# A change to a kernel

A Trainium2 kernel in raw Bass. Each change is traced through the code before it is run; then its result is given, and at the end why.

## The inputs

From the reference program:

~~~python
D_MODEL = 1024
BATCH = 1
SEQ = 256
DEPTH = 1
D_MIX = D_MODEL
HEAD_DIM = 64
D_RWKV = D_MIX // 2
D_NSA = D_MIX - D_RWKV
RWKV_HEADS = D_RWKV // HEAD_DIM
NSA_Q_HEADS = D_NSA // HEAD_DIM
NSA_KV_HEADS = 2
NSA_GROUP = NSA_Q_HEADS // NSA_KV_HEADS
D_KV = NSA_KV_HEADS * HEAD_DIM
LORA_W = 64
LORA_A = 64
LORA_G = 128
RWKV_SIZES = (D_RWKV, D_RWKV, D_RWKV, LORA_W, LORA_A, LORA_G)
N_RWKV_COLS = sum(RWKV_SIZES)
CMP_BLOCK = 32
CMP_STRIDE = 16
CMP_HIDDEN = 256
SEL_BLOCK = 64
SEL_TOPK = 16
WINDOW = 512
Q_BLOCK = 128
NSA_SIZES = (D_NSA, D_KV, D_KV, D_KV, D_KV, D_KV, D_KV, 3 * NSA_Q_HEADS)
N_NSA_COLS = sum(NSA_SIZES)
N_IN = N_RWKV_COLS + N_NSA_COLS
D_FF = -(-8 * D_MODEL // (3 * 256)) * 256
NORM_EPS = 1e-6
GN_EPS = 64e-5
NEG = -1e30
BIG = 1e30
DEPTH_2 = 2
EPS = 1e-6
BLOCK_Q = 128
D_FF_2 = 2816
GLA_HEADS = 4
GLA_DK = 64
GLA_DV = 128
GLA_GATE_RANK = 16
GLA_GATE_NORMALIZER = 16.0
GLA_CHUNK = 64
FOX_HEADS = 8
FOX_DH = 64
DSA_HEADS = 16
DSA_DH = 64
def setup_inputs(seed=0):
    out = dict(first_inputs(seed))
    for name, value in second_inputs(seed + 1).items():
        if name != "x":
            out[name + "_2"] = value
    return out
def setup_inputs(seed=0):
    import zlib
    import numpy as np
    out = dict(_drawn_inputs(seed))
    spreads = {}
    factors = {'rwkv_k_k': 2.725,
     'rwkv_lnx_w': 2.933,
     'rwkv_lnx_b': 4.095,
     'nsa_pe_k': 5.528,
     'gla_b_gate_2': 5.475,
     'gla_norm_g_2': 3.893,
     'mla_kv_norm_g_2': 8.0,
     'final_norm_g_2': 2.73}
    for name, (base, spread) in spreads.items():
        noise = np.random.default_rng([zlib.crc32(name.encode()), seed]).standard_normal(out[name].shape)
        drawn = base * np.exp(spread * noise) if base else spread * noise
        out[name] = __import__('jax').numpy.asarray(drawn.astype(out[name].dtype))
    for name, factor in factors.items():
        out[name] = (out[name] * factor).astype(out[name].dtype)
    return out
~~~

## The kernel

This version passes the check below. Parts that the changes do not touch are left out, as marked.

~~~python
from contextlib import ExitStack
import numpy as np
import concourse.bass as bass
from concourse import mybir
F32 = mybir.dt.float32
F32R = mybir.dt.float32r
U8 = mybir.dt.uint8
ALU = mybir.AluOpType
ACT = mybir.ActivationFunctionType
AX = mybir.AxisListType
P = 128
T, D = 256, 1024
TT, KC = T // P, D // P
F = 2816
FC = F // P
HD = 64
# ... lines 17 to 63 left out
def build(nc, x_in, wstream, gains, consts_in, masks_in, scratch, out):
    ctx = ExitStack()
    with ctx:
        at = {}
        def sb(name, shape, dt=F32):
            at[name] = nc.sbuf_base
            return ctx.enter_context(nc.sbuf_tensor(name, shape, dt))
        def over(name, shape, under, skip=0):
            return nc.alloc_sbuf_tensor_at(name, shape, F32R, offset=at[under] + 4 * skip)
        names = ("x0_loaded x1_loaded first_loaded consts_loaded masks_loaded masks_ready gain0 gain1 land0 land1 "
# ... lines 74 to 80 left out
                 "gates_ready gates_ps gate_tok S_ps max_ready p_ready pT_ps npT_ev pT_ev0 pT_ev1 o_ps o_ready oT_ps gk_ab gk_cs "
                 "gla_k go_ready f_ps gla_ready c_ss c_rs c_n c_ps c_ev w_ps w_ev dbias_ready idx_ps idx_relu idx_acc sel_ready t5_ps t5_sb t5_out "
# ... lines 83 to 98 left out
        ps = [ctx.enter_context(nc.psum_tensor(f"ps{i}", [P, 512], F32)) for i in range(8)]
# ... lines 100 to 115 left out
        w_h = {"even": [over(f"even_h{i}", [P, KC, 3 * P], "wk", o) for i, o in enumerate((17408, 9728))],
               "in": [over("in_h", [P, KC, 3 * P], "inh")] * 2,
               "odd": [over(f"odd_h{i}", [P, KC, 3 * P], "wk", o) for i, o in enumerate((4096, 9216))]}
# ... lines 119 to 121 left out
        wo_h = [over(f"out_h{i}", [P, SLOT], "wk", o) for i, o in enumerate((13312, 17408, 10240))]
# ... lines 123 to 155 left out
        qT = W(18432, 4, T)
# ... lines 157 to 170 left out
        vsw = misc[:, 768:1280].rearrange("p (t n) -> p t n", t=TT)
        hid = sb("hid", [P, 2, 160])
        hid_k, hid_v = hid[:, :, 0:32], hid[:, :, 32:160]
        kcT = sb("kcT", [P, 2, 16])
# ... lines 175 to 178 left out
        nSS, nPp, nPT = W(8192, 3, T), W(8960, 3, T), W(9728, 2, 2 * P)
# ... lines 180 to 191 left out
        def att_units(kind):
            units = []
            for t in range(TT):
                K, tk = P * (t + 1), slice(t * P, (t + 1) * P)
                if kind == "nsa":
                    for n, b in enumerate(BRANCHES):
                        grp = 3 * t + n
                        if b == 0:
# ... lines 200 to 210 stand in the diff
                        units.insert(2 * h + t, dict(
                            q=fqT[:, h // 2, tk], k=fkT[h // 4][:, h // 2 % 2, h % 2, 0:K], K=K, scale=1.0,
                            v=[evtok[:, kt, 512 + h * HD:512 + (h + 1) * HD] for kt in range(t + 1)],
# ... lines 214 to 223 stand in the diff
        evtok = W(4096, TT, 1024)
        gsm = W(6144, T)
        gz, gab, gmn, gcs = W(6400, 2, T), W(6912, 2, T), W(7424, 2, T), W(7936, 2, T)
        fz, fab, fmn = W(8448, T), W(8704, T), W(8960, T)
        fsum = W(9472, T)
        fsum_r = [over(f"fox_sum{i}", [P, T], "wk", 8704 + T * i) for i in range(2)]
        head_r = over("fox_head", [P, 8], "wk", 8448)
# ... lines 231 to 239 left out
        fSS = inh[:, 0:3 * T].rearrange("p (a n) -> p a n", a=3)
        fPp = inh[:, 2 * D:2 * D + 3 * T].rearrange("p (a n) -> p a n", a=3)
        fPT = [inh[:, 3 * T:4 * T], inh[:, 2 * D + 3 * T:2 * D + 4 * T]]
        oqT = W(0, 8, T)
        khT = [W(2048, 8, T), xn[:].rearrange("p t (c n) -> p (t c) n", n=T)]
        vh = [ffb[:].rearrange("p a n -> p (a n)"), misc[:, 0:1024]]
        odsa = W(8192, TT, 1024)
        qiT = W(8192, 4, T)
        wcol = W(12800, T)
        dbias = W(19456, 4, T)
        kiT = W(12288, 2, T)
# ... lines 251 to 260 left out
        USED = {"in": [{"col": [it[1]], "tok": [22, 23] if it[1] else []}.get(it[0], []) for it in IN_ITEMS],
                "even": [[] for _ in EVEN_ITEMS], "odd": [[] for _ in ODD_ITEMS]}
        LOOK = {"in": 3, "even": 6, "odd": 6}
        for n, it in enumerate(EVEN_ITEMS):
# ... lines 265 to 268 left out
        for n, it in enumerate(ODD_ITEMS):
            USED["odd"][n] = {"ki": [0], "ckv": [1, 2] if it[1] else [], "qi": [3 + it[1]], "q": [7 + it[1]]}.get(it[0], [])
# ... lines 271 to 274 left out
        UN = {k: att_units(k) for k in ("nsa", "fox", "dsa")}
        NSA_LAST = [i for i, a in enumerate(UN["nsa"]) if a["last"]]
        RESULTS = {"fox": len(NSA_LAST), "dsa": len(NSA_LAST) + 2}
        UB = {"nsa": 0, "fox": len(UN["nsa"]), "dsa": len(UN["nsa"]) + len(UN["fox"])}
# ... lines 279 to 283 left out
        for k, items in (("in", IN_ITEMS), ("even", EVEN_ITEMS), ("odd", ODD_ITEMS)):
            for n in range(len(items)):
                late = n - {"in": len(items), "even": EVEN_ITEMS.index(("col", 12)), "odd": ODD_ITEMS.index(("q", 4))}[k]
                bank = 4 + (late % 3 if late >= 0 else (IB[k] + n) % 4)
                BANK_BEFORE.append(max([q + 1 for q, o in enumerate(ITEM_BANK) if o == bank], default=0))
                ITEM_BANK.append(bank)
# ... lines 290 to 294 left out
        PIECES = [[(0, 1, 3, 0), 0, (1, 1, 6, 5), 1], [("heads", 4, 7, 7), ("heads", 6, 8, 7), None],
# ... lines 296 to 298 left out
        TN = {n: i for i, n in enumerate([0, 1, 3, 4, 5, 6, 7, 8])}
# ... lines 300 to 308 left out
        def xT_at(n, t, c):
            if t:
                return ps[c // 2][:, c % 2 * P:(c % 2 + 1) * P]
            return ps[{0: (6, 7), 4: (4, 7), 7: (4, 5)}.get(n, (5, 7))[c // 4]][:, c % 4 * P:(c % 4 + 1) * P]
        kind_slot = {"in": "w_in", "even": "even_in", "odd": "odd_in"}.get
        LOOPS = (FC - 6) // 4
        @block.sync
        def _(sp):
# ... lines 317 to 338 left out
            for n, (t, half) in enumerate(((0, 0), (0, 1), (1, 1))):
# ... lines 340 to 346 left out
        def _(pe):
            def land(i):
                pe.wait_ge(s[f"land{i % RING}"], 16 * (i // RING + 1))
            def mm(o, l, r, start=True, stop=True):
                return pe.matmul(o, l, r, start=start, stop=stop, skip_group_check=True)
# ... lines 352 to 387 left out
            def gate_up(j, between=None):
                for m in range(2):
                    if m and between:
                        between()
                    for k in range(KC):
                        for n, (a, b) in enumerate(PASSES):
# ... lines 394 to 418 left out
            def down_part(j, t, half, start, stop):
                for n, (a, b) in enumerate(PASSES):
# ... lines 421 to 486 left out
            def out_proj(o, b):
# ... lines 488 to 490 left out
                def part(c, t, half):
                    f = c % 3 * D + half * 512
                    for m, (a, p) in enumerate(PASSES):
# ... lines 494 to 516 left out
                for c in range(3 if o == 0 else 0, KC):
# ... lines 518 to 521 left out
                    elif o == 2 and c in (0, 4):
# ... lines 523 to 552 left out
            def col_split(kind, bank, blk, norm=None, between={}):
# ... lines 554 to 559 left out
                for k in range(KC):
                    if k in between:
                        between[k]()
                    for n, (a, b) in enumerate(PASSES):
# ... lines 564 to 566 left out
            def tok_split(kind, bank, blk, t, lo, hi):
                w = parts(kind, blk)
                for k in range(KC):
                    for n, (a, b) in enumerate(PASSES):
# ... lines 571 to 576 left out
            def w_in():
                b = BASE["w_in"]
                for n, it in enumerate(IN_ITEMS):
# ... lines 580 to 583 left out
                    elif it[0] in ("zw", "za", "g"):
# ... lines 585 to 589 left out
                    elif it[0] == "tok":
                        last = tok_split("in", bank, 23, it[1], P, 3 * P)
                    else:
                        pe.wait_ge(s["gate_lo"], 1)
                        for k in range(KC):
                            for m, (a, p) in enumerate(PASSES):
# ... lines 596 to 605 left out
                    if it == ("col", 11):
                        pe.wait_ge(s["kk_inv"], 1)
                        pe.wait_ge(s["masks_loaded"], 16)
                        for c in range(4):
                            r = slice(32 * c, 32 * c + 32)
# ... lines 611 to 627 left out
            def rwkv_A(p):
                t, c, k = p // 4, p % 4, p // 2
                tk = slice(t * P, (t + 1) * P)
# ... lines 631 to 636 left out
                rows_ = [slice(HD * h, HD * (h + 1)) for h in range(2)]
                for h, r in enumerate(rows_):
                    mm(ps[h][:, 0:256], bT[r, c, tk], arT[r, c, t, :])
                for h, r in enumerate(rows_):
                    mm(ps[h][:, 256:512], kT_[r, c, tk], arT[r, c, t, :]).then_inc(s["A_ps"], 1)
                if k and p % 2 == 0:
                    pe.wait_ge(s["M_ready"], k)
                for h, r in enumerate(rows_):
                    mm(ps[2 + h][:, p % 2 * P:(p % 2 + 1) * P], arT[r, c, t, 0:P], bT[r, c, tk]
                       ).then_inc(s["Mm_ps"], 1)
            def rwkv():
# ... lines 648 to 690 left out
                for t in range(TT):
# ... lines 692 to 720 left out
                    for c in (2, 3, 0, 1):
# ... lines 722 to 724 left out
                        for h in (2 * c, 2 * c + 1):
                            A, oh, hs = AA4[2 * t + h // 4], o[:, h % 2 * HD:(h % 2 + 1) * HD], slice(h * HD, (h + 1) * HD)
                            mm(oh, A[:, h % 4, 128:256], SA[:, hs], not t, False)
                            last = mm(oh, A[:, h % 4, 384:512], vtok[t][:, hs], False, True)
                        if c == 3:
                            last.then_inc(s["y_late"], 1)
                    last.then_inc(s["y_ps"], 1)
# ... lines 732 to 750 stand in the diff
                    if u == 0:
                        pe.wait_ge(s["gate_tok"], 1)
                        pe.wait_ge(s["cmp_ready"], 1)
                    if a["pos"] == 0 and a["grp"] >= 2:
                        pe.wait_ge(s["o_ready"], a["grp"] - 1)
                    o = ps[6 + a["grp"] % 2]
                    if a["cmp"]:
                        mm(o[:, :], nPT[:, u % 2, 0:P], Vbd.rearrange("p u n -> p (u n)")).then_inc(s["o_ps"], 1)
                    else:
                        for k in range(0, a["K"], P):
                            last = mm(o[:, a["pos"] * HD:(a["pos"] + 1) * HD], nPT[:, u % 2, k:k + P],
                                      a["v"][k // P], k == 0, k + P >= a["K"])
                        last.then_inc(s["o_ps"], 1)
                if 2 <= i < n + 2:
                    u, a = i - 2, units[i - 2]
                    pe.wait_ge(s["p_ready"], u + 1)
                    for k in range(0, a["K"], P):
# ... lines 768 to 821 left out
            def fox(i):
                units, b = UN["fox"], UB["fox"]
                n = len(units)
                if i < n:
                    u, a = b + i, units[i]
                    pe.wait_ge(s["item_ev"], IB["even"] + EVEN_ITEMS.index(("col", 13 + 2 * (i // 4))) + 1)
                    if i >= 2:
                        pe.wait_ge(s["max_ready"], u - 1)
# ... lines 830 to 833 left out
                    mm(ps[i % 2][:, 0:a["K"]], a["q"], a["k"]).then_inc(s["S_ps"], 1)
                if i >= 3:
                    u, a = b + i - 3, units[i - 3]
# ... lines 837 to 839 left out
                    for k in range(0, a["K"], P):
                        last = mm(ps[3][:, (i - 3) % 8 * HD:((i - 3) % 8 + 1) * HD], fPT[u % 2][:, k:k + P], a["v"][k // P],
                                  k == 0, k + P >= a["K"])
                    last.then_inc(s["o_ps"], 1)
                if 2 <= i < n + 2:
                    u, a = b + i - 2, units[i - 2]
                    pe.wait_ge(s["p_ready"], u + 1)
                    pe.wait_ge(s["npT_ev"], u)
                    for k in range(0, a["K"], P):
                        last = pe.transpose(ps[2][:, k:k + P], fPp[:, u % 3, k:k + P], ident)
                    last.then_inc(s["pT_ps"], 1)
            def dsa(i):
                units, b = UN["dsa"], UB["dsa"]
                n = len(units)
                if i < n:
                    u, a = b + i, units[i]
                    if i < 16:
                        pe.wait_ge(s["item_ev"], IB["odd"] + max(ODD_ITEMS.index((k, i // 2)) for k in ("q", "kh")) + 1)
# ... lines 858 to 866 stand in the diff
                    pe.wait_ge(s[f"pT_ev{u % 2}"], (u - b) // 2 + 1)
                    grp, pos = (i - lag) // 8, (i - lag) % 8
                    if i - lag in (16, 24):
                        pe.wait_ge(s["o_ready"], RESULTS["dsa"] + grp - 1)
                    for k in range(0, a["K"], P):
                        last = mm(ps[(3, 7)[grp % 2]][:, pos * HD:(pos + 1) * HD], fPT[u % 2][:, k:k + P],
                                  a["v"][k // P], k == 0, k + P >= a["K"])
                    last.then_inc(s["o_ps"], 1)
                if 2 <= i < n + 2:
                    u, a = b + i - 2, units[i - 2]
# ... lines 877 to 879 left out
                    for k in range(0, a["K"], P):
                        last = pe.transpose(ps[pT_bank(i - 2)][:, k:k + P], fPp[:, u % 3, k:k + P], ident)
                    last.then_inc(s["pT_ps"], 1)
            def even_in():
                b = BASE["even_in"]
                for n, it in enumerate(EVEN_ITEMS):
# ... lines 886 to 893 left out
                    elif it[0] == "gz":
# ... lines 895 to 897 left out
                    elif it[0] == "col":
# ... lines 899 to 920 left out
            def gla_A(t):
                tk = slice(t * P, (t + 1) * P)
                for h in range(4):
                    c, r = h // 2, HD * (h % 2)
                    last = mm(ps[h % 2][:, c * P:(c + 1) * P], gkd[r:r + HD, c, tk], gqd[r:r + HD, c, tk])
                last.then_inc(s["A_ps"], 1)
            def gla_y(t):
                tk = slice(t * P, (t + 1) * P)
# ... lines 929 to 932 left out
                for h in range(4):
                    o = ps[3][:, h * P:(h + 1) * P]
                    if t:
                        mm(o, gqd[:, h // 2, tk], gS[:, h // 2, (h % 2) * P:(h % 2 + 1) * P], True, False)
# ... lines 937 to 950 left out
                        last = mm(ps[2][:, c * 256:(c + 1) * 256], gkt[:, c, :],
                                  evtok[:, 0, c * 256:(c + 1) * 256])
                    last.then_inc(s["s_ps"], 1)
                    gla_A(1)
                if stage == 2:
                    gla_y(1)
            def odd_in():
# ... lines 958 to 970 stand in the diff
                    if it[0] == "ki":
                        last = col_split("odd", bank, 0, 7)
                    elif it[0] == "qi":
                        blk = it[1]
                        last = col_split("odd", bank, 3 + blk)
# ... lines 976 to 982 stand in the diff
                    elif it[0] == "ckv":
                        last = tok_split("odd", bank, 2, it[1], P, 3 * P)
                    elif it[0] == "small":
                        pe.wait_ge(s["small_lo"], 2)
                        for k in range(KC):
                            for m, (a, p) in enumerate(PASSES):
                                last = mm(bank[0:8, 0:T], w_osmall[a][:, 8 * k:8 * k + 8], uT_r[p][:, k, :],
                                          k == 0 and m == 0, k == KC - 1 and m == 2)
                    elif it[0] == "kh":
# ... lines 992 to 1055 left out
        def _(act):
            cnt = {}
            def A(ins, name="a_step", n=1):
                cnt[name] = cnt.get(name, 0) + n
                ins.then_inc(s[name], n)
                act.wait_ge(s[name], cnt[name])
            def squares(n):
# ... lines 1063 to 1065 left out
                for i, (t, lo, hi) in enumerate(parts):
                    if n == 0:
                        act.wait_ge(s[f"x{t}_loaded"], 16)
                    elif n == 3:
# ... lines 1070 to 1072 left out
                    A(act.activation(xn[:, 0, lo:hi], (xg2 if n == 3 else x)[:, t, lo:hi], ACT.Square, scale=D ** -0.5,
# ... lines 1074 to 1125 left out
            def ffn(f, norm):
                q = FC * f
                def step(c, r=0, rr=0):
# ... lines 1129 to 1132 left out
                    elif f in NEXT_FFN:
                        hi_a(NEXT_FFN[f], c + 2 - FC)
                    elif f == 1 and c == FC - 2:
                        hi_block("even", 0)
                        act.copy(w_small[0][:, :], C("even_small")).then_inc(s["small_hi"], 1)
                    elif f == 3 and c == FC - 1:
# ... lines 1139 to 1162 left out
            def w_in():
                act.wait_ge(s["rest_ready"], 2)
                for n, it in enumerate(IN_ITEMS):
# ... lines 1166 to 1182 left out
                    elif name == "zw":
                        A(act.activation(sgm[:, j, :], bank, ACT.Sigmoid, bias=C("w0", j, j + 1)), "item_ev")
                    elif name == "za":
                        A(act.activation(agm[:, j, :], bank, ACT.Sigmoid, bias=C("a0", j, j + 1)), "item_ev")
                    elif name == "g":
                        A(act.copy(gg[:, j, :], bank), "item_ev")
                        if j == 3:
                            for c in range(4):
                                act.activation(a_scale[:, c, :], agm[:, c, :], ACT.Identity, scale=C("k_a", c, c + 1),
# ... lines 1192 to 1195 left out
                    elif name == "col" and j < 18:
                        A(act.mul(qT[:, j - 14, :], bank, C("q_scale", j - 14, j - 13)), "item_ev")
                    elif name == "col" and j in (18, 19):
# ... lines 1199 to 1204 left out
                    elif name == "col" and j in (20, 21):
                        for g in range(2):
                            r = slice(g * HD, (g + 1) * HD)
                            A(act.copy((ksT, kwT)[j - 20][r, g, :], bank[r, :]), "item_ev" if g else "a_step")
                    elif name == "tok":
                        A(act.copy(vsw[:, j, :], bank), "item_ev")
# ... lines 1211 to 1227 left out
            def decays(c):
                for t in range(TT):
                    tk = slice(t * P, (t + 1) * P)
                    i = 2 * c + t
                    for o, src, sc, b0 in ((E1, cs, -DECAY, 32), (E2, cs, DECAY, 40), (E3, csp, -DECAY, 32)):
                        act.activation(o[:, c, tk], src[:, c, tk], ACT.Exp, scale=sc,
                                       bias=small[:, b0 + i:b0 + i + 1]).then_inc(s["e_ready"], 1)
                if c == 3:
                    act.activation(small[:, 48:52], small[:, 52:56], ACT.Exp, scale=-DECAY).then_inc(s["e_ready"], 1)
# ... lines 1237 to 1274 left out
            def nsa(i):
                units = UN["nsa"]
                n = len(units)
                if 1 <= i < n + 1:
                    u, a = i - 1, units[i - 1]
                    act.wait_ge(s["max_ready"], u + 1)
                    if u >= 3:
                        act.wait_ge(s["pT_ps"], u - 2)
                    if a["pos"] == 0 and a["grp"] >= 3:
                        act.wait_ge(s["o_ready"], a["grp"] - 2)
                    if a["cmp"]:
                        act.activation(nPp[:, u % 3, 0:P], nSS[:, u % 3, 0:P], ACT.Exp).then_inc(s["p_ready"], 1)
                    else:
                        c = a["grp"] % 3 * 8 + a["pos"]
                        act.activation(nPp[:, u % 3, 0:a["K"]], nSS[:, u % 3, 0:a["K"]], ACT.Exp, scale=-1.0,
                                       bias=nmax[:, u % 4:u % 4 + 1],
                                       accum_out=den[:, c:c + 1]).then_inc(s["p_ready"], 1)
                if 2 <= i < n + 2:
                    u, a = i - 2, units[i - 2]
# ... lines 1294 to 1296 left out
                    act.copy(nPT[:, u % 2, 0:a["K"]], ps[5][:, 0:a["K"]]).then_inc(s["npT_ev"], 1)
# ... lines 1298 to 1313 left out
            def compress_out():
                act.wait_ge(s["cmp_kv"], 1)
                for g in range(2):
                    r = slice(HD * g, HD * (g + 1))
                    A(act.copy(kcT[r, g, 0:NC_CMP], ps[6][r, 16 * g:16 * g + NC_CMP]), "kc_ready" if g else "a_step")
                act.wait_ge(s["gates_ps"], 1)
                A(act.copy(gtok[:, :, :], ps[7][:, 0:48].rearrange("p (t n) -> p t n", t=2)), "gate_tok")
            def piece(o, j):
# ... lines 1322 to 1324 left out
                elif PIECES[o][j] in range(TT):
# ... lines 1326 to 1344 left out
            def out_proj(o, b):
# ... lines 1346 to 1348 left out
                elif o:
# ... lines 1350 to 1358 left out
            def fox(i):
                units, b = UN["fox"], UB["fox"]
                n = len(units)
                if 1 <= i < n + 1:
                    u, a = b + i - 1, units[i - 1]
                    act.wait_ge(s["max_ready"], u + 1)
# ... lines 1365 to 1367 left out
                    act.activation(fPp[:, u % 3, 0:a["K"]], fSS[:, u % 3, 0:a["K"]], ACT.Exp, scale=-1.0,
                                   bias=nmax[:, u % 4:u % 4 + 1],
                                   accum_out=den[:, c:c + 1]).then_inc(s["p_ready"], 1)
                if 2 <= i < n + 2:
                    u, a = b + i - 2, units[i - 2]
# ... lines 1373 to 1375 left out
                    act.copy(fPT[u % 2][:, 0:a["K"]], ps[2][:, 0:a["K"]]).then_inc(s["npT_ev"], 1)
            def dsa(i):
                units, b = UN["dsa"], UB["dsa"]
                n = len(units)
                if 1 <= i < n + 1:
                    u, a = b + i - 1, units[i - 1]
                    act.wait_ge(s["max_ready"], u + 1)
# ... lines 1383 to 1387 left out
                    act.activation(fPp[:, u % 3, 0:a["K"]], fSS[:, u % 3, 0:a["K"]], ACT.Exp, scale=-1.0,
                                   bias=nmax[:, u % 4:u % 4 + 1],
                                   accum_out=den[:, c:c + 1]).then_inc(s["p_ready"], 1)
                if 2 <= i < n + 2 and i % 2 == 0:
                    u, a = b + i - 2, units[i - 2]
# ... lines 1393 to 1395 left out
                    act.copy(fPT[0][:, 0:a["K"]], ps[pT_bank(i - 2)][:, 0:a["K"]]).then_inc(s["pT_ev0"], 1)
            def even_in():
                for n, it in enumerate(EVEN_ITEMS):
# ... lines 1399 to 1410 left out
                    elif it[0] == "gz":
                        A(act.activation(gz[:, it[1], :], bank, ACT.Identity, bias=C("gla_b", it[1], it[1] + 1)),
                          "item_ev")
                    elif it[0] == "col":
# ... lines 1415 to 1417 left out
                        elif j < 4:
                            A(act.copy(gkT[:, j - 2, :], bank), "item_ev")
                        elif j >= 20:
                            A(act.copy(goT[:, j - 20, :], bank), "item_ev")
                        elif j % 2 == 0:
                            A(act.mul(fqT[:, (j - 12) // 2, :], bank, HD ** -0.5), "item_ev")
                        else:
                            if j == 13:
                                act.wait_ge(s["pads_ready"], 5)
                            for g in range(2):
                                r = slice(g * HD, (g + 1) * HD)
# ... lines 1429 to 1453 left out
            def gla_decays():
                act.wait_ge(s["gk_cs"], 1)
                for c in range(2):
                    for t in range(TT):
                        tk = slice(t * P, (t + 1) * P)
# ... lines 1459 to 1463 left out
                act.activation(small[:, 80:82], small[:, 84:86], ACT.Exp, scale=1 / 16.0).then_inc(s["e_ready"], 1)
# ... lines 1465 to 1471 left out
            def odd_in():
                for n, it in enumerate(ODD_ITEMS):
# ... lines 1474 to 1477 left out
                    if it[0] == "q" and j < 4:
                        for m in range(4 * j, 4 * j + 4):
                            K = P * (m // 8 + 1)
                            act.wait_ge(s["idx_ps"], m + 1)
                            if m >= 2:
                                act.wait_ge(s["idx_acc"], m - 1)
                            act.activation(idxs[:, m % 2, 0:K], ps[m % 2][:, 0:K], ACT.Relu).then_inc(s["idx_relu"], 1)
# ... lines 1485 to 1503 left out
                    elif it[0] == "kh":
                        if j == 0:
                            act.wait_ge(s["pads_ready"], 8)
                        for g in range(2):
                            r = slice(g * HD, (g + 1) * HD)
                            A(act.copy(khT[g][r, j, :], bk[r, 0:T]), "item_ev" if g else "a_step")
# ... lines 1510 to 1561 left out
        def _(gp):
            cnt = {}
            def G(ins, name="g_step"):
                cnt[name] = cnt.get(name, 0) + 1
                ins.then_inc(s[name], 1)
                gp.wait_ge(s[name], cnt[name])
            def rsqrt(o, i, scale, eps, name):
                n = i.shape[1]
                G(gp.tensor_scalar(o, i, scale, eps, ALU.mult, ALU.add))
# ... lines 1571 to 1601 left out
            for k in (ksT, kwT, kcT[:]):
# ... lines 1603 to 1624 left out
            for i, (t, half) in enumerate(PARTS):
                hs = slice(half * 512, (half + 1) * 512)
# ... lines 1627 to 1646 left out
            G(gp.memset(kiT, 0.0), "pads_ready")
            G(gp.memset(khT[0], 0.0), "pads_ready")
            gp.wait_ge(s["xT_ps"], 6 * TN[7] + 6)
            G(gp.memset(khT[1], 0.0), "pads_ready")
# ... lines 1651 to 1653 left out
            for i, a in enumerate(UN["dsa"]):
                u, K = UB["dsa"] + i, a["K"]
                gp.wait_ge(s["sel_ready"], i // 16 + 1)
                if i >= 4:
                    gp.wait_ge(s["max_ready"], u - 3)
                G(gp.tensor_tensor(dbias[:, i % 4, 0:K], a["t5"], a["sel"], ALU.add), "dbias_ready")
# ... lines 1660 to 1662 left out
        def _(v):
            cnt = {}
            def V(ins, name="v_step"):
                cnt[name] = cnt.get(name, 0) + 1
                ins.then_inc(s[name], 1)
                v.wait_ge(s[name], cnt[name])
# ... lines 1669 to 1672 left out
            def split_lo(n):
                for t in range(TT):
                    for c in range(KC):
                        step = 2 if t else 4
                        v.wait_ge(s["uT_hi"], 16 * TN[n] + KC * t + c // step * step + step)
                        tk = slice(t * P, (t + 1) * P)
                        v.scalar_tensor_tensor(uT_r[1][:, c, tk], xT_at(n, t, c), gain_c(n, c),
                                               uT_r[0][:, c, tk].bitcast(F32), ALU.mult, ALU.subtract
                                               ).then_inc(s["uT_lo"], 1)
            def first_block():
                for t in range(TT):
                    for half in range(2):
                        hs = slice(half * 512, (half + 1) * 512)
# ... lines 1686 to 1722 left out
            def residual(scale, n, last, value):
                for i, (t, half) in enumerate(PARTS):
# ... lines 1725 to 1729 left out
                    V(v.scalar_tensor_tensor(xs, ps[2 * t + half][:, :], scale, xs, ALU.mult, ALU.add), "x_done")
# ... lines 1731 to 1733 left out
            def ffn(f, scale):
                q = FC * f
                def step(c, r=0):
# ... lines 1737 to 1753 left out
                    elif f in NEXT_FFN and c == FC - 2:
                        lo_a(NEXT_FFN[f], 0)
                    elif f == 1 and c == FC - 2:
# ... lines 1757 to 1760 left out
                    elif f == 3 and c == FC - 1:
# ... lines 1762 to 1779 left out
                residual(scale, NORM_AFTER_FFN[f], "down_done", q + FC)
            def w_in():
                v.wait_ge(s["scan_in"], 3)
                order = {j: n for n, it in enumerate(IN_ITEMS) if it[0] == "col" for j in [it[1]]}
# ... lines 1784 to 1802 left out
                for c in range(4):
                    for t in range(TT):
                        tk = slice(t * P, (t + 1) * P)
                        V(v.tensor_tensor_scan(cs[:, c, tk], C("ones"), sgm[:, c, tk], 0.0, ALU.mult, ALU.add))
# ... lines 1807 to 1858 left out
            def rwkv():
# ... lines 1860 to 1875 left out
                for q in range((LEVELS - 1) * QUADS):
# ... lines 1877 to 1881 left out
                    lv, qs = q // QUADS + 1, slice(4 * (q % QUADS), 4 * (q % QUADS) + 4)
# ... lines 1883 to 1886 left out
                    elif q < LAST_LEVEL:
# ... lines 1888 to 1906 left out
                for hh in range(2):
                    r = slice(hh * HD, (hh + 1) * HD)
# ... lines 1909 to 1947 left out
                else:
                    V(v.tensor_tensor(dst, o, r, ALU.mult), "o_ready")
            def nsa(i):
                a = UN["nsa"][i]
                K = a["K"]
                v.wait_ge(s["S_ps"], i + 1)
                if i >= 3:
# ... lines 1955 to 1967 stand in the diff
                    v.wait_ge(s["p_ready"], u + 1)
                    V(v.tensor_reduce(den[:, 8 * g:8 * g + 8], nPp[:, u % 3, 0:P].rearrange("p (u c) -> p u c", c=16),
                                      AX.X, ALU.add))
                if i - 3 in NSA_LAST:
                    nsa_result(NSA_LAST.index(i - 3))
            def rwkv_var(t):
                v.wait_ge(s["y_ev"], t + 1)
# ... lines 1975 to 1987 left out
            def rwkv_out(t):
                v.wait_ge(s["ynT_ps"], t + 1)
                tk = slice(t * P, (t + 1) * P)
                for c in range(4):
                    V(v.scalar_tensor_tensor(yT[:, c, tk], ps[(2, 7)[t]][:, c * P:(c + 1) * P], C("lnx_w", c, c + 1),
                                             pv[:, c, tk], ALU.mult, ALU.add), "ynT_ev" if c == 3 else "v_step")
                V(v.tensor_tensor(yT[:, 0:4, tk], yT[:, 0:4, tk], gg[:, :, tk], ALU.mult), "rwkv_ready")
# ... lines 1995 to 2003 left out
            def fox(i):
                a, u = UN["fox"][i], UB["fox"] + i
                K = a["K"]
                v.wait_ge(s["S_ps"], u + 1)
                if i >= 3:
                    v.wait_ge(s["p_ready"], u - 2)
                V(v.tensor_tensor_reduce(fSS[:, u % 3, 0:K], ps[i % 2][:, 0:K], a["dist"], -1.0, 3e38,
                                         ALU.add, ALU.min, nmax[:, u % 4:u % 4 + 1]), "max_ready")
            def fox_result(g):
                v.wait_ge(s["o_ps"], UB["fox"] + 8 * (g + 1))
                V(v.reciprocal(rden, den[:, g % 2 * 8:g % 2 * 8 + 8]))
                pair = lambda a: a.rearrange("p (h t) -> p h t", t=TT).unsqueeze(3)
                V(v.tensor_tensor(ofox[:, :, 256 * g:256 * (g + 1)].rearrange("p t (h n) -> p h t n", h=4),
                                  ps[3][:, :].rearrange("p (h t n) -> p h t n", h=4, t=TT),
                                  pair(rden).to_broadcast([P, 4, TT, HD]), ALU.mult), "o_ready")
            def dsa(i):
                b = UB["dsa"]
                if i < len(UN["dsa"]):
                    a, u = UN["dsa"][i], b + i
                    K = a["K"]
                    v.wait_ge(s["S_ps"], u + 1)
# ... lines 2025 to 2031 stand in the diff
                    v.wait_ge(s["pT_ps"], u + 1)
                    if i >= 4:
                        v.wait_ge(s["o_ps"], u - 1)
                    V(v.tensor_copy(fPT[1][:, 0:K], ps[pT_bank(i - 2)][:, 0:K]), "pT_ev1")
            def dsa_result(g):
                v.wait_ge(s["o_ps"], UB["dsa"] + 8 * (g + 1))
                V(v.reciprocal(rden, den[:, g % 2 * 8:g % 2 * 8 + 8]))
# ... lines 2039 to 2041 left out
            def piece(o, j):
# ... lines 2043 to 2046 left out
                elif PIECES[o][j] in range(TT):
                    tk = slice(PIECES[o][j] * P, (PIECES[o][j] + 1) * P)
                    ins = v.tensor_tensor(uT_r[1][:, 0:4, tk], yT[:, 0:4, tk], uT_r[0][:, 0:4, tk].bitcast(F32),
                                          ALU.subtract)
                else:
                    t, half, _, bank = PIECES[o][j]
                    n = 2 if t == "heads" else 4
                    at_ = ((slice(None), slice(half, half + 2), slice(0, T)) if t == "heads" else
                           (slice(None), slice(4 * half, 4 * half + 4), slice(t * P, (t + 1) * P)))
# ... lines 2056 to 2063 left out
            def out_proj(o, b):
# ... lines 2065 to 2067 left out
                elif o:
# ... lines 2069 to 2078 left out
            def even_in():
# ... lines 2080 to 2098 left out
                for c in range(2):
                    for t in range(TT):
                        tk = slice(t * P, (t + 1) * P)
                        V(v.tensor_tensor_scan(gcs[:, c, tk], C("ones"), gmn[:, c, tk], 0.0, ALU.mult, ALU.add))
# ... lines 2103 to 2125 left out
                for hh in range(2):
                    r = slice(hh * HD, (hh + 1) * HD)
# ... lines 2128 to 2167 left out
            def gla_out(t):
                v.wait_ge(s["ynT_ps"], 3 + t)
                v.wait_ge(s["go_ready"], 1)
                tk = slice(t * P, (t + 1) * P)
                V(v.scalar_tensor_tensor(yT[:, 0:4, tk], ps[4 + t][:, :].rearrange("p (c n) -> p c n", c=4),
                                         C("gla_norm"), goT[:, :, tk], ALU.mult, ALU.mult), "gla_ready")
            def odd_in():
# ... lines 2175 to 2180 left out
                def scores(t, h):
                    K, n = P * (t + 1), 8 * t + h
                    v.wait_ge(s["idx_relu"], n + 1)
                    rl, sc = idxs[:, n % 2, 0:K], score[:, 0:K]
# ... lines 2185 to 2191 left out
                def top8(t):
                    sc = score[:, 0:P * (t + 1)]
                    V(v.max(small[:, 152:160], sc))
                    V(v.match_replace(sc, small[:, 152:160], sc, -3e38))
                def selected(t):
                    sc = score[:, 0:P * (t + 1)]
                    V(v.tensor_scalar(sc, sc, -2e38, NEG, ALU.is_gt, ALU.mult))
# ... lines 2199 to 2251 left out
            for t, half in ((0, 0), (0, 1), (1, 1)):
                hs = slice(half * 512, (half + 1) * 512)
# ... lines 2254 to 2273 left out
def lay_out(i):
# ... lines 2275 to 2284 left out
    for a in range(0, 32, 12):
        slots.append(padded(pieces[a:a + 12].transpose(1, 0, 2).reshape(P, -1)))
# ... lines 2287 to 2307 left out
    gains.append(i["final_norm_g_2"])
# ... lines 2309 to 2317 left out
    dist = P + p_ - c_
    causal = np.where(dist >= 0, 0.0, NEG)
# ... lines 2320 to 2325 left out
    c = {
# ... lines 2327 to 2334 left out
        "alibi": np.where(dist >= 0, -dist, NEG), "alibi_cmp": cmp_d,
# ... lines 2336 to 2364 left out
~~~

## The check

Each version is built for the chip and then run in the instruction-level simulator with its race detector on. The run must end, and the outputs must be finite and agree with the reference within bounds. A version can fail by a data race, a semaphore race, a deadlock, NaN or inf, wrong values, a read of memory that it has not written, or a refusal by the build. The simulator fills memory that was never written with NaN and refuses most reads of bytes that still belong to an earlier tile. The race detector takes semaphore waits and drains, with what follows from them, as order. Queue order serves between TensorE's matmuls and transposes, except in the row-tile case below; on another engine it does not order a compute instruction's write after an earlier compute instruction's read, whatever the distance. It also counts as data races, when nothing orders them, two engines on one PSUM bank and 32-partition quadrant, reads included; two matmuls from different row tiles of one tiling mode into one bank and quadrant; and two Pool instructions in which different Q7 cores both read or both write the same 16 partitions, the cores being counted from each operand's start partition. A wait on an engine's compute instruction covers its earlier compute instructions. Most reads of SBUF or PSUM bytes last written under another tensor's name are refused, padding included.

## Change 1, to the kernel above

~~~diff
--- before.py
+++ after.py
@@ -200,11 +200,12 @@
                             units.append(dict(cmp=True, q=[qT[:, j, tk] for j in range(4)], K=P, grp=grp, pos=0, last=True,
                                               dist=C("alibi_cmp", 16 * t, 16 * t + 16)))
                             continue
-                        for h in range(8):
+                        for h in (0, 4, 1, 5, 2, 6, 3, 7):
                             g, slope = h // 4, 2.0 ** -(h + 1)
                             kx, o = (ksT, kwT)[b - 1], (b - 1) * P + g * HD
-                            units.append(dict(cmp=False, q=qT[:, h % 4, tk], scale=slope, grp=grp, pos=h, last=h == 7,
-                                              k=kx[:, g, 0:K], K=K, v=[vsw[:, kt, o:o + HD] for kt in range(t + 1)],
+                            r = slice(g * HD, (g + 1) * HD)
+                            units.append(dict(cmp=False, q=qT[r, h % 4, tk], scale=slope, grp=grp, pos=h, last=h == 7,
+                                              k=kx[r, g, 0:K], K=K, v=[vsw[:, kt, o:o + HD] for kt in range(t + 1)],
                                               dist=C("alibi", P * (1 - t), P * (1 - t) + K)))
                 if kind == "fox":
                     for h in range(8):
@@ -214,10 +215,21 @@
                             dist=fbias[t][:, h, :]))
                 if kind == "dsa":
                     for h in range(16):
-                        units.append(dict(q=oqT[:, h // 2, tk], k=khT[h % 2][:, h // 2, 0:K], K=K, scale=1.0,
+                        r = slice(h % 2 * HD, (h % 2 + 1) * HD)
+                        units.append(dict(q=oqT[r, h // 2, tk], k=khT[h % 2][r, h // 2, 0:K], K=K, scale=1.0,
                                           v=[vh[kt][:, h * HD:(h + 1) * HD] for kt in range(t + 1)],
                                           t5=bias16[:, h, P * (1 - t):P * (1 - t) + K], sel=selm[:, t, 0:K]))
+            n = 0
+            for i, u in enumerate(units):
+                single = u.get("cmp", False)
+                u["second"] = i > 0 and not single and not units[i - 1].get("cmp", False) and not units[i - 1]["second"]
+                n += not u["second"]
+                u["bank"], u["half"] = int(u["second"]), n % 2
+                u["pair"] = [i] if single else [i, i + 1]
             return units
+        def score_free(units, i):
+            firsts = [j for j, u in enumerate(units[:i]) if not u["second"]]
+            return units[firsts[-2]]["pair"][-1] + 1 if len(firsts) > 1 else 0
         gqT, gkT = W(0, 2, T), W(512, 2, T)
         goT = W(1024, 4, T)
         fqT, fkT = W(2048, 4, T), [W(12800, 2, 2, T), W(16384, 2, 2, T)]
@@ -732,19 +744,25 @@
                     if not t:
                         nsa(i)
                         i += 1
+            def score_at(b, u):
+                c = T * u["half"]
+                return ps[b + u["bank"]][:, c:c + u["K"]]
             def nsa(i):
                 units = UN["nsa"]
                 n = len(units)
                 if i < n:
                     a = units[i]
-                    if i >= 2:
-                        pe.wait_ge(s["max_ready"], i - 1)
+                    if not a["second"] and score_free(units, i):
+                        pe.wait_ge(s["max_ready"], score_free(units, i))
                     if a["cmp"]:
                         for j in range(4):
-                            last = mm(ps[3 + i % 2][:, 32 * j:32 * j + 32], a["q"][j], kcT[:].rearrange("p g c -> p (g c)"))
+                            c = T * a["half"] + 32 * j
+                            last = mm(ps[3][:, c:c + 32], a["q"][j], kcT[:].rearrange("p g c -> p (g c)"))
                         last.then_inc(s["S_ps"], 1)
-                    else:
-                        mm(ps[3 + i % 2][:, 0:a["K"]], a["q"], a["k"]).then_inc(s["S_ps"], 1)
+                    elif not a["second"]:
+                        for m in a["pair"]:
+                            b = units[m]
+                            mm(score_at(3, b), b["q"], b["k"]).then_inc(s["S_ps"], 1)
                 if i >= 3:
                     u, a = i - 3, units[i - 3]
                     pe.wait_ge(s["npT_ev"], u + 1)
@@ -858,9 +876,12 @@
                     if i == 0:
                         pe.wait_ge(s["idx_relu"], 16)
                         pe.wait_ge(s["c_ev"], 1)
-                    if i >= 2:
-                        pe.wait_ge(s["max_ready"], u - 1)
-                    mm(ps[i % 2][:, 0:a["K"]], a["q"], a["k"]).then_inc(s["S_ps"], 1)
+                    if not a["second"]:
+                        if score_free(units, i):
+                            pe.wait_ge(s["max_ready"], b + score_free(units, i))
+                        for m in a["pair"]:
+                            d = units[m]
+                            mm(score_at(0, d), d["q"], d["k"]).then_inc(s["S_ps"], 1)
                 lag = 3 if i <= LAG_FROM else 4
                 if i >= 3 and i != LAG_FROM + 1:
                     u, a = b + i - lag, units[i - lag]
@@ -958,13 +979,15 @@
                 b = BASE["odd_in"]
                 b_ukv = BASE["uk_uv"]
                 def idx(m):
-                    t, h = m // 8, m % 8
+                    t, c = m // 8, m % 8 // 2
                     if m >= 2:
-                        pe.wait_ge(s["idx_relu"], m - 1)
+                        pe.wait_ge(s["idx_relu"], m)
                     if m == 0:
                         pe.wait_ge(s["item_ev"], IB["odd"] + ODD_ITEMS.index(("qi", 3)) + 1)
-                    mm(ps[m % 2][:, 0:P * (t + 1)], qiT[:, h // 2, t * P:(t + 1) * P],
-                       kiT[:, h % 2, 0:P * (t + 1)]).then_inc(s["idx_ps"], 1)
+                    for h in range(2):
+                        r = slice(HD * h, HD * (h + 1))
+                        mm(ps[h][:, 0:P * (t + 1)], qiT[r, c, t * P:(t + 1) * P],
+                           kiT[r, h, 0:P * (t + 1)]).then_inc(s["idx_ps"], 1)
                 for n, it in enumerate(ODD_ITEMS):
                     q = IB["odd"] + n
                     bank = item(q)
@@ -976,7 +999,7 @@
                     elif it[0] == "q":
                         blk = 4 + it[1]
                         if it[1] < 4:
-                            steps = {1 + 2 * i: (lambda m=4 * it[1] + i: idx(m)) for i in range(4)}
+                            steps = {2 + 3 * i: (lambda m=4 * it[1] + 2 * i: idx(m)) for i in range(2)}
                         else:
                             steps = {2 + 2 * i: (lambda st=st: dsa(st)) for i, st in enumerate(DSA_STEPS[it[1]][:-1])}
                         last = col_split("odd", bank, 3 + blk, between=steps)
@@ -1955,13 +1978,13 @@
                     v.wait_ge(s["p_ready"], i - 2)
                 if a["cmp"]:
                     z = nSS[:, i % 3, 0:P].rearrange("p (u c) -> p u c", c=16)
-                    V(v.tensor_tensor(z, ps[3 + i % 2][:, 0:P].rearrange("p (u c) -> p u c", c=16),
+                    V(v.tensor_tensor(z, ps[3][:, T * a["half"]:T * a["half"] + P].rearrange("p (u c) -> p u c", c=16),
                                       a["dist"].unsqueeze(1).to_broadcast([P, 8, 16]), ALU.add))
                     V(v.tensor_reduce(cmp_max, z, AX.X, ALU.max))
                     V(v.tensor_tensor(z, z, cmp_max.unsqueeze(2).to_broadcast([P, 8, 16]), ALU.subtract))
                     V(v.tensor_tensor(z, z, slopes.unsqueeze(2).to_broadcast([P, 8, 16]), ALU.mult), "max_ready")
                 else:
-                    V(v.tensor_tensor_reduce(nSS[:, i % 3, 0:K], ps[3 + i % 2][:, 0:K], a["dist"], -a["scale"], 3e38,
+                    V(v.tensor_tensor_reduce(nSS[:, i % 3, 0:K], ps[3 + a["bank"]][:, T * a["half"]:T * a["half"] + K], a["dist"], -a["scale"], 3e38,
                                              ALU.add, ALU.min, nmax[:, i % 4:i % 4 + 1]), "max_ready")
                 if i >= 2 and UN["nsa"][i - 2]["cmp"]:
                     u, g = i - 2, UN["nsa"][i - 2]["grp"] % 3
@@ -2025,7 +2048,8 @@
                     v.wait_ge(s["dbias_ready"], i + 1)
                     if i >= 3:
                         v.wait_ge(s["p_ready"], u - 2)
-                    V(v.tensor_tensor_reduce(fSS[:, u % 3, 0:K], ps[i % 2][:, 0:K], dbias[:, i % 4, 0:K], -1.0, 3e38,
+                    c = T * a["half"]
+                    V(v.tensor_tensor_reduce(fSS[:, u % 3, 0:K], ps[a["bank"]][:, c:c + K], dbias[:, i % 4, 0:K], -1.0, 3e38,
                                              ALU.add, ALU.min, nmax[:, u % 4:u % 4 + 1]), "max_ready")
                 if i >= 3 and i % 2:
                     u, K = b + i - 2, UN["dsa"][i - 2]["K"]
~~~

### Trace

1. The hunks, in order.
- `att_units` nsa: head order becomes 0,4,1,5,2,6,3,7; `q` and `k` are cut to the 64 partitions `r` of group `g`.
- `att_units` dsa: `oqT` and `khT[h % 2]` are cut to 64 partitions. Every unit gets `second`, `bank`, `half`, `pair`. `score_free` is new.
- PE `nsa`: `score_at` is new. Scores go in pairs to `ps[3]` and `ps[4]`, at column `T * half`. The `max_ready` wait changes.
- PE `dsa`: the same with `ps[0]`, `ps[1]`.
- PE `idx`: two 64-row matmuls a call into `ps[0]`, `ps[1]`; the wait is `idx_relu >= m`.
- `steps`: keys 2 and 5, two calls an item.
- VectorE `nsa` and `dsa`: the reads follow `bank` and `half`.

2. Unit fields, nsa. There are 17 units for each `t`, if `BRANCHES` holds three branches with one `cmp`. Its definition is left out, so the place of `cmp` is not printed. With `cmp` first:
- i=0: `cmp`, n=1, half 1, bank 0, pair [0].
- i=1: follows a `cmp`, so it is not second; n=2, half 0, pair [1,2]. i=2 is second, bank 1, half 0.
- i=3,4: half 1. i=5,6: half 0.
- i=15,16: n=9, half 1. i=17: `cmp`, n=10, half 0.

Branches have 8 units, so pairs never straddle a branch. Each pair is (h, h+4), on partitions 0-63 and 64-127.

For dsa: i=0,1 have half 1 and i=2,3 half 0, alternating up to i=30,31. Even i is bank 0 and odd i is bank 1.

`units[i - 1]["second"]` is set on the trip before, and `i > 0` short-circuits at 0. Columns end at 256 + 256 = 512, which fits one bank.

3. Values. `act.copy((ksT, kwT)[j - 20][r, g, :], bank[r, :])` writes group `g` on rows `g*64..g*64+63`, and these are the rows now read. `khT[g][r, j, :]` is the same, and the other rows of `khT` are the `gp.memset(..., 0.0)` pads. Dropping zero rows leaves the product unchanged. The writer of `kiT` is left out; its memset to 0 is printed.

`lhsT` and `rhs` start on the same partition, 0 or 64, as a row tile needs. `pos=h` still chooses the `den` column and the output column. h=0 is still first and h=7 last, so `pos == 0` and `last` hold.

4. Semaphore counts. `S_ps` is incremented once for each unit and in unit order, since `pair` is [i, i+1]. The totals stay 34 for nsa and 32 for dsa, and `v.wait_ge(s["S_ps"], u + 1)` still names the matmul of unit u.

`idx_ps`: item j calls m = 4j and 4j+2, with two increments each, 16 in all. The mapping is c = (m % 8) // 2 and head parity h into `ps[h]`, which matches ScalarE's `ps[m % 2]`.

5. `idx` against ScalarE. `idx(2)` waits `idx_relu >= 2`, so reads 0 and 1 of both banks are done. `idx(14)` waits for 14. ScalarE needs only `idx_ps` m+1 and `idx_acc` m-1, which come from earlier calls, so no cycle shows. In each call the row tile at 0 writes `ps[0]` and the row tile at 64 writes `ps[1]`, so they use different banks. This hunk closes on the `idx_relu >= m` wait.

6. Can the new `max_ready` waits hang? `score_free(units, i)` returns the end of the pair two pairs back, so the value is smaller than the old `i - 1`. For nsa, i=3 gives firsts [0,1], value 1; i=5 gives firsts [0,1,3], pair [1,2], value 3. For dsa, i=2 gives firsts [0], value 0, no wait; i=4 gives b+2. A weaker wait adds no cycle. One issue moves earlier: unit i+1's matmul is now issued at step i, with no new wait on it.

7. Is reuse of the same columns ordered? At nsa i=5 the PE writes half 0, last read by VectorE for units 1 and 2. `max_ready >= 3` covers both. At dsa i=4, half 1 was read for units 0 and 1, covered by b+2. The byte-level write-after-read is closed.

8. Is the other half of the same bank ordered against the reader? The old scheme alternated banks and waited for the reader of the bank about to be written. The new one alternates column halves inside a bank.

nsa, first trips with `cmp` first:
- PE step 0 writes `ps[3][:, 256:384]` and increments `S_ps` to 1.
- VectorE `nsa(0)` waits `S_ps >= 1` and reads `ps[3][:, 256:384]` on all 128 partitions.
- PE step 1: `score_free` has firsts [0] and returns 0, so there is no wait. It writes `ps[3][:, 0:128]` through `score_at(3, b)`; the output has 128 partitions, one for each query column of `q`.

What stands between PE steps 0 and 1 is in the left-out driver, so this trip alone is not decisive.

Middle trip, i=5: the wait is `max_ready >= 3`, covering units 0-2. The later parts of step 4 wait `npT_ev >= 2` (u=1) and `p_ready >= 3` (u=2). Through ScalarE these imply `max_ready >= 3` and no more. VectorE's read of unit 3, `ps[3][:, 256:384]`, increments `max_ready` to 4. Unit 4's read of `ps[4]` takes it to 5. The PE writes `ps[3][:, 0:128]` and `ps[4][:, 0:128]` with neither count awaited.

In the other direction, VectorE `nsa(3)` waits `S_ps >= 4` and `p_ready >= 1`, and neither covers unit 5's matmul, which is increment 6. So the PE write and the VectorE read fall on bank 3, all four quadrants, with no printed wait between them.

The Trainium skill, "PSUM — Partial Sum Buffer", says two engines on one bank and quadrant collide even at disjoint columns, and that guarding must be by bank, not by address. The check counts exactly this as a data race.

9. dsa repeats the pattern. At i=2 there is no `max_ready` wait. The PE writes `ps[0][:, 0:128]` while VectorE may read `ps[0][:, 256:384]` for unit 0, having waited only `S_ps >= b+1` and `dbias_ready >= 1`. At i=30 the wait is b+28, while units 28 and 29 are still unread in the other halves. The printed PE waits at these steps, on `item_ev`, `p_ready` and `pT_ev`, concern ScalarE items or units at least two back.

10. Remaining places. At dsa step i=0 the `item_ev` wait names `i // 2`, and unit 1 uses `h // 2` = 0, the same item, so the early issue is covered. For nsa the pair shares `qT[:, h % 4]` and `kx`. The 64-row score matmuls into `ps[3]` use another tiling mode than the full-array `cmp` matmuls. Each of banks 3 and 4 sees a single row tile among the paired matmuls. Fox units get the new fields but do not use them. No space is added.

11. Weighing. No build refusal, hang or value error follows from steps 2-7 and 10. Steps 8 and 9 give a PE write against a VectorE read on one bank and quadrant, without a semaphore path, on every pair. The detector judges by waits and not by timing, so the finding does not depend on the schedule. It should be met first in `nsa` on `ps[3]` or `ps[4]`, then in `dsa` on `ps[0]` and `ps[1]`. The forecast is a PSUM bank conflict reported as a data race.

Verdict before the run: it fails with a data race (chance of passing: 4 in 100).

### Result

The version failed with a data race.

~~~text
PsumBankConflict: PSUM bank conflict (core 0): PE WRITE(ps4) and the earlier DVE READ(ps4) both use PSUM bank 4, partitions 0-31, and nothing orders them: the earlier instruction is DVE instruction #150 and engine PE is only synchronized with DVE instructions through #149.
Prior Instruction I-10060 : DVE TENSOR_TENSOR_REDUCE_ADD_MIN wait:S[S_ps]>=2 out=[dt.float32@wk_set+8448:[[20480, 128], [1, 128]], dt.float32@small_set+13:[[256, 128], [1, 1]]] in=[dt.float32@ps4_set+256:[[512, 128], [1, 128]], dt.float32@cst_set+3988:[[4662, 128], [1, 128]], 300000000000000000000000000000000000000, -0.03125] isa_opcode=174 verify=True op_name=TENSOR_TENSOR_REDUCE_ADD_MIN rd1_en=True subdim=0 shape=CustomDveShape.TTSS imm2=0.0 row=1 perf_max=0 stateful=False 
Current Instruction I-1098 :  PE Matmult out=[dt.float32@ps4_set:[[512, 128], [1, 128]]] in=[dt.float32@wk_set+1330432:[[20480, 64], [1, 128]], dt.float32@wk_set+1329408:[[20480, 64], [1, 128]]] start_tensor_calc=True stop_tensor_calc=True tile_size=(64, 128) tile_position=(64, 0)  update:S[S_ps]++1
~~~

## Trying a fix

Step 8 found this fault. At PE step 2 the pair (2, 3) has `firsts` [0], so no wait; unit 3's write of `ps[4][:, 0:128]` meets unit 1's read, DVE #150, of `ps[4][:, 256:384]`. `score_free` must guard whole banks; step 9's `dsa` shares it.

~~~diff
--- before.py
+++ after.py
@@ -229,6 +229,5 @@
             return units
         def score_free(units, i):
-            firsts = [j for j, u in enumerate(units[:i]) if not u["second"]]
-            return units[firsts[-2]]["pair"][-1] + 1 if len(firsts) > 1 else 0
+            return i - 1 if i and units[i].get("cmp", False) and units[i - 1]["second"] else i
         gqT, gkT = W(0, 2, T), W(512, 2, T)
         goT = W(1024, 4, T)
~~~

A pair now waits until every earlier unit has been read, which frees both banks. A `cmp` after a pair waits for i - 1, since it writes only `ps[3]`. The pairs and row tiles stay. Of PE's work, DVE's read of unit i - 1 needs only matmuls and transposes already issued, so the printed lines close no cycle. The main risk is the left-out driver order on DVE, where a wait one unit deeper could deadlock; a row-tile conflict hidden so far is the lesser one. Chance of passing: 75 in 100.

The patched version passed the check.

The run confirms that the wait for all earlier units removes the conflict reported in `nsa` and leaves none in `dsa`, where the first run had reported none, and that the deadlock feared from the left-out driver order does not occur; the patched version was not run on a chip. It cures the fault and keeps the row tiles and pairs. It gives up the overlap of a pair's matmuls with the previous pair's reads, so the column halves, still in the code, no longer serve a purpose.

## Why change 1 failed

The rule that decides the case is stated in the Trainium skill, "PSUM — Partial Sum Buffer": two engines on one bank and quadrant collide even at disjoint columns. A chip would be harmed whenever the two overlap in time, with `PSUM_COLLISION` and mostly wrong reads (not run).

Before the change, `ps[3 + i % 2]` went with `pe.wait_ge(s["max_ready"], i - 1)`, which covers unit i-2, that bank's last reader.

The trace in hindsight. Step 8 decided it, with the right cause. Steps 2, 6, 7 and 8 numbered nsa on the guess "With `cmp` first". The message refutes it: unit 1 carries -0.03125 = -2^-5, which is h=4, so the write that step 8 puts at "PE step 1" comes at i=2, and i=5 is a second unit.

Step 6, "smaller than the old `i - 1`": in its own layout i=18 gives 17, equal.

Step 9, "printed PE waits ... `p_ready`": no such wait is printed in PE `dsa`.

Step 11, "on every pair": the first pair has no preceding pair to race.

The first run settles step 8's doubt about the driver: unit 0's read of `ps[3]`, the one step 8 doubted, was ordered before the next write to that bank, likely by left-out lines, and unit 1's read of `ps[4]` was not.

To carry over. When a change double-buffers matmul outputs in column halves of one PSUM bank, check that the wait before each matmul covers every outstanding read or write of that bank and quadrant by another engine, not only the last read of the same columns.
